# A change to a kernel

A Trainium2 kernel in Tile. Each change is traced through the code before it is run; then its result is given, and at the end why.

## The inputs

From the reference program:

~~~python
D_MODEL = 2048
BATCH = 1
SEQ = 256
DEPTH = 1
CHUNK = 64
Q_BLOCK = 128
SB_HEAD_DIM = 128
SB_WIDTH = D_MODEL // 4
SB_HEADS = SB_WIDTH // SB_HEAD_DIM
FOX_HEAD_DIM = 128
FOX_WIDTH = D_MODEL // 4
FOX_HEADS = FOX_WIDTH // FOX_HEAD_DIM
RWKV_HEAD_DIM = 64
RWKV_WIDTH = D_MODEL // 2
RWKV_HEADS = RWKV_WIDTH // RWKV_HEAD_DIM
DECAY_LORA = 64
AAA_LORA = 64
GATE_LORA = 160
RWKV_IN = 3 * RWKV_WIDTH + DECAY_LORA + AAA_LORA + GATE_LORA
N_BRANCHES = 3
N_IN = 3 * SB_WIDTH + 3 * FOX_WIDTH + FOX_HEADS + RWKV_IN + N_BRANCHES * D_MODEL
D_FF = 4 * D_MODEL
RMS_EPS = 1e-6
RWKV_GN_EPS = 64e-5
kernel_name = 'hybrid_sb_fox_rwkv7_block'
_drawn_inputs = setup_inputs
def setup_inputs(seed: int = 0) -> dict:
    key = jax.random.key(seed)
    ks = jax.random.split(key, 24)
    L, D = DEPTH, D_MODEL
    def nrm(k, shape, scale):
        return jax.random.normal(k, shape, jnp.float32) * scale
    return {
        'x': nrm(ks[0], (BATCH, SEQ, D), 1.0),
        'norm_mix_pre': 1.0 + nrm(ks[1], (L, D), 0.05),
        'norm_mix_post': 1.0 + nrm(ks[2], (L, D), 0.05),
        'norm_mlp_pre': 1.0 + nrm(ks[3], (L, D), 0.05),
        'norm_mlp_post': 1.0 + nrm(ks[4], (L, D), 0.05),
        'w_in': nrm(ks[5], (L, D, N_IN), D ** -0.5),
        'b_forget': 1.0 + nrm(ks[6], (L, FOX_HEADS), 0.5),
        'rwkv_mu': jax.random.uniform(ks[7], (L, RWKV_IN), jnp.float32),
        'rwkv_w0': nrm(ks[8], (L, RWKV_WIDTH), 0.5),
        'rwkv_w_up': nrm(ks[9], (L, DECAY_LORA, RWKV_WIDTH), 0.5 * DECAY_LORA ** -0.5),
        'rwkv_a0': nrm(ks[10], (L, RWKV_WIDTH), 0.1),
        'rwkv_a_up': nrm(ks[11], (L, AAA_LORA, RWKV_WIDTH), 0.5 * AAA_LORA ** -0.5),
        'rwkv_g_up': nrm(ks[12], (L, GATE_LORA, RWKV_WIDTH), GATE_LORA ** -0.5),
        'rwkv_k_k': 0.85 + nrm(ks[13], (L, RWKV_WIDTH), 0.05),
        'rwkv_k_a': 1.0 + nrm(ks[14], (L, RWKV_WIDTH), 0.05),
        'rwkv_r_k': nrm(ks[15], (L, RWKV_HEADS, RWKV_HEAD_DIM), 0.1),
        'rwkv_ln_w': 1.0 + nrm(ks[16], (L, RWKV_WIDTH), 0.05),
        'rwkv_ln_b': nrm(ks[17], (L, RWKV_WIDTH), 0.01),
        'w_branch_a': nrm(ks[18], (L, SB_WIDTH, D), SB_WIDTH ** -0.5),
        'w_branch_b': nrm(ks[19], (L, FOX_WIDTH, D), FOX_WIDTH ** -0.5),
        'w_branch_c': nrm(ks[20], (L, RWKV_WIDTH, D), RWKV_WIDTH ** -0.5),
        'w_out': nrm(ks[21], (L, D, D), D ** -0.5),
        'w_mlp_up': nrm(ks[22], (L, D, D_FF), D ** -0.5),
        'w_mlp_down': nrm(ks[23], (L, D_FF, D), D_FF ** -0.5),
    }
def setup_inputs(seed=0):
    import zlib
    import numpy as np
    out = dict(_drawn_inputs(seed))
    spreads = {}
    factors = {'rwkv_k_k': 52.361, 'rwkv_ln_w': 2.799, 'rwkv_ln_b': 25.048}
    for name, (base, spread) in spreads.items():
        noise = np.random.default_rng([zlib.crc32(name.encode()), seed]).standard_normal(out[name].shape)
        drawn = base * np.exp(spread * noise) if base else spread * noise
        out[name] = __import__('jax').numpy.asarray(drawn.astype(out[name].dtype))
    for name, factor in factors.items():
        out[name] = (out[name] * factor).astype(out[name].dtype)
    return out
~~~

## The kernel

This version passes the check below. Parts that the changes do not touch are left out, as marked.

~~~python
import itertools
import math
from contextlib import ExitStack
import numpy as np
import concourse.bass as bass
import concourse.tile as tile
from concourse import mybir
from concourse._compat import with_exitstack
F32 = mybir.dt.float32
F32R = mybir.dt.float32r
AF = mybir.ActivationFunctionType
ALU = mybir.AluOpType
AX = mybir.AxisListType
PSUM = bass.MemoryType.PSUM
T = 256
D = 2048
KT = 16
# ... lines 18 to 35 left out
for _n, _w in (("ident", 128), ("ones", 128), ("bones", 128), ("trig", 128), ("cen", 128),
# ... lines 37 to 42 left out
def hybrid_block(ctx, tc, xt, x, gains, params, consts, lora, gup, wst, out):
    nc = tc.nc
    V, A, G, PE = nc.vector, nc.scalar, nc.gpsimd, nc.tensor
# ... lines 46 to 52 left out
    def nm(s):
        uid[0] += 1
        return f"{s}_{uid[0]}"
    def gps():
        return pg.tile([128, 512], F32, tag="gps", name=nm("gps"), bufs=4)
    def mps():
        return pm.tile([128, 512], F32, tag="mps", name=nm("mps"), bufs=4)
# ... lines 60 to 73 left out
    def CR(name):
        c0 = CC[name][0] - 128
        return cr[:, c0:c0 + 128]
    def twice(o, w, hi, lo):
        PE.matmul(o, w, hi, start=True, stop=False)
        PE.matmul(o, w, lo, start=False, stop=True)
    def P(name, i=0, r=slice(0, 128)):
        return par[r, PC[name] + i:PC[name] + i + 1]
    done = {}
# ... lines 83 to 88 left out
    def step():
        if mix[0] is None or fin[0] or (wait[0] is not None and wait[0] not in done):
# ... lines 91 to 97 left out
        if isinstance(r, tuple):
# ... lines 99 to 102 left out
            if r[0] == "stage":
                hold[0] = r[2] if len(r) > 2 else 2.0
            return r[0] != "stage"
# ... lines 106 to 131 left out
    def wsplit(raw, n=None, now=True):
# ... lines 133 to 135 left out
        wq.append((hi, lo))
        low = lambda: V.tensor_tensor(lo, raw, hi.bitcast(F32), ALU.subtract)
# ... lines 138 to 145 left out
    def gemm(ps, hi, lo, pks, first, last, tick=lambda: None):
# ... lines 147 to 157 left out
        ps = gps()
# ... lines 159 to 162 left out
    def tok(pks, lag=1, mid=(), cols=((0, 512),), pre=None):
        ps = [gps(), gps()]
# ... lines 165 to 173 left out
        for k0 in range(0, n, 2):
# ... lines 175 to 177 left out
            if k0 >= n - 2 * lag:
                prod(hl, k0, 0)
                kept.append((hl, k0))
# ... lines 181 to 193 left out
        for a, b in cols:
            for i, (hl, k0) in enumerate(kept):
# ... lines 196 to 205 left out
    def split(src, dst, scale=None):
        if scale is None:
            A.activation(dst[:, 0:T], src, AF.Copy)
            V.tensor_tensor(dst[:, T:], src, dst[:, 0:T].bitcast(F32), ALU.subtract)
        else:
            ins = A.activation(dst[:, 0:T], src, AF.Copy, scale=scale)
            V.scalar_tensor_tensor(dst[:, T:], src, scale, dst[:, 0:T].bitcast(F32), ALU.mult, ALU.subtract)
# ... lines 213 to 216 left out
        A.activation(y, t, AF.Exp, scale=-0.5)
# ... lines 218 to 224 left out
    rp = p1.enter_context(tc.tile_pool(name="rp", bufs=1))
# ... lines 226 to 228 left out
        return rp.tile([128, T], F32, tag="g1", name=nm("g1"), bufs=21)
    z = tmp()
    G.memset(z, 0.0)
# ... lines 232 to 235 left out
    G.memset(dum, 0.0)
# ... lines 237 to 263 left out
    for i, v in enumerate((CE, GN_EPS, -0.5, 0.5)):
        G.memset(cst[:, i:i + 1], v)
# ... lines 266 to 270 left out
    ps = mps()
# ... lines 272 to 275 left out
    def xsplit(k):
        if k < 6:
            u = rp.tile([128, 512], F32R, tag="BK", name=nm("xpk"), bufs=8)
        elif k < 11:
            u = rp.tile([128, 512], F32R, tag="AX", name=nm("xpk"), bufs=5)
# ... lines 281 to 283 left out
        xpk.append(u)
# ... lines 285 to 307 left out
    def part(u, q, lo):
        hi, raw = w[u, q][0], rawq[u, q]
        if lo:
            V.tensor_tensor(w[u, q][1], raw, hi.bitcast(F32), ALU.subtract)
# ... lines 312 to 376 left out
    side.append(lambda: const(ones, consts[:, 128:128 + NR]))
    side.append(rounded)
    side.append(lambda: const(con, consts[:, 128 + NR:]))
    wpos[0] = 8
    def norm():
        ps = mps()
# ... lines 383 to 395 left out
    def column():
        ps = mps()
# ... lines 398 to 410 left out
    for h, n in enumerate((0, 0, 0, 0, 1, 3, 4, 3)):
        ps = qb[h] if h < 4 else unit(xpk)
        qk.append(g1())
# ... lines 414 to 425 left out
    def few():
        wz.append(rp.tile([128, KT, 64], F32, tag="m", name="wz", bufs=4))
# ... lines 428 to 432 left out
    side.append(few)
    done["sbq"], done["sbk"] = qk[:4], qk[4:]
    def sb_mix():
        yield ("need", "sb")
        q, k, v = done["sbq"], done["sbk"], done["sbv"]
# ... lines 438 to 441 left out
        for h in range(4):
            ps = mps()
# ... lines 444 to 446 left out
            yield ("stage", 0.1, 0.0) if h == 1 else 0.1
        for hp in range(2):
            hs = slice(2 * hp, 2 * hp + 2)
            V.tensor_scalar(m0[:, hs], z[:, hs], 0.0, None, ALU.min)
            V.scalar_tensor_tensor(t[:, hs], m0[:, hs], 2.0, z[:, hs], ALU.mult, ALU.subtract)
            A.activation(t[:, hs], t[:, hs], AF.Exp)
            yield 2.0
        A.activation(t, t, AF.Ln, bias=1.0)
        for hp in range(2):
            hs = slice(2 * hp, 2 * hp + 2)
            V.tensor_tensor(t[:, hs], m0[:, hs], t[:, hs], ALU.subtract)
            V.tensor_tensor(z[:, hs], t[:, hs], z[:, hs], ALU.subtract)
            for h in (2 * hp, 2 * hp + 1):
                for c in (0, 256):
                    G.tensor_tensor(z[:, h, c:c + 128], z[:, h, c:c + 128], C("mst"), ALU.mult)
            yield ("stage", 1.8, 2 + 6 * hp)
        for hp in range(2):
            hs = slice(2 * hp, 2 * hp + 2)
            for l in (zh, zl):
                l.append(rp.tile([128, 2, 384], F32R, tag="m", name=nm("zs"), bufs=4))
            A.activation(zh[hp], z[:, hs], AF.Copy)
            V.tensor_tensor(zl[hp], z[:, hs], zh[hp].bitcast(F32), ALU.subtract)
            yield ("stage", 0.9, 2)
        for hp in range(2):
            ps = mps()
            o = ps.rearrange("p (a b) -> p a b", a=2)
            PE.matmul(o, CR("trig"), zh[hp][:, :, 0:256], start=True, stop=False)
            PE.matmul(o, CR("trig"), zl[hp][:, :, 0:256], start=False, stop=False)
            PE.matmul(o[:, :, 128:256], CR("ones"), zh[hp][:, :, 256:384], start=False, stop=False)
            PE.matmul(o[:, :, 128:256], CR("ones"), zl[hp][:, :, 256:384], start=False, stop=True)
# ... lines 477 to 479 left out
        ps = mps()
        for hp in range(2):
            twice(ps[:, 256 * hp:256 * hp + 256].rearrange("p (a b) -> p a b", a=2), CR("trig"),
# ... lines 483 to 485 left out
        for hp in range(2):
            hs = slice(2 * hp, 2 * hp + 2)
            A.activation(m0[:, hs], m0[:, hs], AF.Exp)
            for h in (2 * hp, 2 * hp + 1):
                for c in (0, 256):
                    G.tensor_tensor(m0[:, h, c:c + 128], m0[:, h, c:c + 128], C("mst"), ALU.mult)
            yield ("stage", 0.2, 1 + 8 * hp)
        out = []
        for h in range(4):
            ps = mps()
# ... lines 496 to 499 left out
            out.append(y)
            yield 0.35
        done["ya"] = out
    def fox_mix():
        yield ("need", "fox")
        q, k, v, f = done["foxq"], done["foxk"], done["foxv"], done["zz"]
# ... lines 506 to 514 left out
        V.scalar_tensor_tensor(lf, m0, 2.0, lf, ALU.mult, ALU.subtract)
        A.activation(lf, lf, AF.Exp)
        A.activation(lf, lf, AF.Ln, bias=1.0)
        V.tensor_tensor(m0, m0, lf, ALU.subtract)
        G.memset(one, 1.0)
# ... lines 520 to 524 left out
        V.tensor_tensor(ls[R, 1, :], lf, ls[R, 0, :].bitcast(F32), ALU.subtract)
        yield ("stage", 3.0, 4)
        ps = mps()
# ... lines 528 to 533 left out
        for hp in range(2):
            ps = mps()
# ... lines 536 to 540 left out
        for h in range(4):
            ps = mps()
            PE.matmul(ps[:, 0:128], q[h][:, 0:128], k[h][:, 0:128], start=True, stop=True)
            PE.matmul(ps[:, 128:384], q[h][:, 128:256], k[h], start=True, stop=True)
            V.scalar_tensor_tensor(w[:, h, 0:128], ps[:, 0:128], ATT_SCALE, cb[:, h, 0:128], ALU.mult, ALU.subtract)
            V.scalar_tensor_tensor(w[:, h, 128:384], ps[:, 128:384], ATT_SCALE, cb[:, h, :], ALU.mult, ALU.subtract)
# ... lines 547 to 551 left out
        V.tensor_reduce(mx[:, 0:4], w[:, :, 0:128], AX.X, ALU.max)
        V.tensor_reduce(mx[:, 4:8], w[:, :, 128:384], AX.X, ALU.max)
# ... lines 554 to 559 left out
        yield ("stage", 0.1)
        V.reciprocal(ri, su)
        for h in range(4):
            V.tensor_scalar(w[:, h, 0:128], w[:, h, 0:128], ri[:, h:h + 1], None, ALU.mult)
            V.tensor_scalar(w[:, h, 128:384], w[:, h, 128:384], ri[:, 4 + h:5 + h], None, ALU.mult)
            yield ("stage" if h == 3 else "go", 0.4, 3)
        for hp in range(2):
            for h in (2 * hp, 2 * hp + 1):
                ps = mps()
# ... lines 569 to 571 left out
            yield ("stage", 0.2)
        out = []
        for hp in range(2):
            for h in (2 * hp, 2 * hp + 1):
                ps = mps()
# ... lines 577 to 580 left out
                out.append(y)
            yield ("stage", 0.8)
        done["yb"] = out
    def narrow():
        ps = gps()
# ... lines 586 to 589 left out
    def shift(ps, i, dst, n=128):
        b, t = tmp(), tmp()
        zp = rp.tile([128, T + 1], F32, tag="zp", name=nm("zp"), bufs=2)
        G.memset(zp[:, 0:1], 0.0)
# ... lines 594 to 603 left out
    def rwkv_lora():
        yield ("need", "lora")
        xl, sy, zz = done["zx"], done["zy"], done["zz"]
# ... lines 607 to 614 left out
        for t, src in ((xs, xl), (ss, sy)):
            A.activation(t[:, 0, :], src, AF.Copy)
            V.tensor_tensor(t[:, 1, :], src, t[:, 0, :].bitcast(F32), ALU.subtract)
        st = rp.tile([96, T], F32R, name="st")
        A.activation(st, zz[0:96], AF.Copy)
        V.tensor_tensor(st[64:96], zz[64:96], st[64:96].bitcast(F32), ALU.subtract)
        done["xl"], done["sy"], done["sz"] = xs, ss, st
        yield 2.4
    def pair(tag="AX", bufs=5):
        return rp.tile([128, 2, T], F32R, tag=tag, name=nm("hl"), bufs=bufs)
    def heads(ps, hi, lo):
        twice(ps, CR("bones"), *(t.rearrange("p a b -> p (a b)") for t in (hi, lo)))
    def rwkv_half(hf):
        PR = range(4 * hf, 4 * hf + 4)
        xl, sy, sz = done["xl"], done["sy"], done["sz"]
# ... lines 630 to 637 left out
        for i2 in range(2):
            hi, lo = pair(), pair()
            for i, p in enumerate(PR[2 * i2:2 * i2 + 2]):
                yield ("need", f"k{p}")
                kx[p] = done[f"k{p}"]
                s = tmp()
                A.activation(s, kx[p], AF.Square, scale=P("kk", p))
                A.activation(hi[:, i, :], s, AF.Copy)
                V.tensor_tensor(lo[:, i, :], s, hi[:, i, :].bitcast(F32), ALU.subtract)
            hls.append((hi, lo))
            yield 0.8
        A.activation(lor[0], lraw, AF.Copy)
        V.tensor_tensor(lor[1], lraw, lor[0].bitcast(F32), ALU.subtract)
        yield ("stage", 0.8, 3)
        pss = []
        for hi, lo in hls:
            pss.append(mps())
            heads(pss[-1], hi, lo)
        sc, sqs = B6[:, 4:6, :], []
        for i2, ps in enumerate(pss):
            sq = rp.tile([128, 2, T], F32, tag="AX", name=nm("sq"), bufs=5)
            V.tensor_scalar(sq, ps.rearrange("p (a b) -> p a b", a=2), 1e-24, None, ALU.max)
            A.activation(B6[:, 2 * i2:2 * i2 + 2, :], sq, AF.Ln, scale=float(2.0 ** 20))
            sqs.append(sq)
        yield ("stage", 1.0, 1)
        A.activation(B6[:, 0:2, :], B6[:, 0:2, :], AF.Exp, scale=-0.5)
        A.activation(B6[:, 2:4, :], B6[:, 2:4, :], AF.Exp, scale=-0.5)
        yield ("stage", 0.1, 1)
        for i2, sq in enumerate(sqs):
            ri = B6[:, 2 * i2:2 * i2 + 2, :]
            V.tensor_scalar(ri, ri, 1024.0, None, ALU.mult)
            V.tensor_tensor(sc, ri, ri, ALU.mult)
            yield 1.2
            V.tensor_tensor(sc, sc, sq, ALU.mult)
            V.tensor_scalar(sc, sc, -0.5, 1.5, ALU.mult, ALU.add)
            V.tensor_tensor(ri, ri, sc, ALU.mult)
            yield 1.9
        SC = rp.tile([128, 32, 128], F32, tag="SC", name=nm("SC"), bufs=1)
        At, Bt, Kt, Xt, bon = {}, {}, {}, {}, {}
        ecol = rp.tile([128, 4, 4], F32, tag="ecol", name=nm("ecol"), bufs=2)
        kps, low = {}, []
        def gates(i, p):
            if i % 2 == 0:
                low[:] = mps(), mps()
                for u in range(2):
                    c = 128 * (i + u)
                    for n, (a, b) in enumerate(((0, 0), (0, 1), (1, 0))):
                        for o, r in zip(low, (slice(0, 64), slice(64, 128))):
                            PE.matmul(o[:, T * u:T * u + T], lor[a][r, c:c + 128], xl[r, b, :], start=n == 0,
                                      stop=n == 2)
            ps, ps2 = (o[:, T * (i % 2):T * (i % 2) + T] for o in low)
            lw = rp.tile([128, T], F32, tag="lw", name=nm("lw"), bufs=1)
            c = rp.tile([128, T], F32, tag="cs", name=nm("cs"), bufs=1)
            th = rp.tile([128, T], F32, tag="tha", name=nm("tha"), bufs=1)
            em = rp.tile([128, T], F32, tag="em", name=nm("em"), bufs=1)
            ep = rp.tile([128, 4, 65], F32, tag="ep", name=nm("ep"), bufs=1)
            A.activation(lw, ps, AF.Tanh, scale=0.5, bias=wah[:, p:p + 1])
            A.activation(th, ps2, AF.Tanh, scale=0.5, bias=wah[:, 8 + p:9 + p])
            A.activation(lw, lw, AF.Identity, scale=CE, bias=cst[:, 0:1])
            V.tensor_tensor_scan(c, C("scan"), lw, 0.0, ALU.mult, ALU.add)
            yield ("stage", 0.7, 0.7)
            c4 = c.rearrange("p (c t) -> p c t", c=4)
            G.memset(ep[:, :, 0:1], 1.0)
            A.activation(ep[:, :, 1:65], c4, AF.Exp)
            A.activation(em, c, AF.Exp, scale=-1.0)
            G.tensor_copy(ecol[:, i, :], ep[:, :, 64])
            kp = g1()
            A.activation(kp, th, AF.Identity, scale=wah[:, 16 + p:17 + p], bias=oka[:, p:p + 1])
            V.tensor_tensor(kp, kp, kx[p], ALU.mult)
            kn[p] = rp.tile([128, T], F32, tag="kkr", name=nm("kkr"), bufs=1)
            V.scalar_tensor_tensor(kn[p], kx[p], P("kk", p), rin[i], ALU.mult, ALU.mult)
            V.scalar_tensor_tensor(th, th, 1.0, em, ALU.add, ALU.mult)
            At[p] = rp.tile([128, 4, 128], F32, tag="AX", name=nm("At"), bufs=5)
            Bt[p] = rp.tile([128, 4, 128], F32, tag="BK", name=nm("Bt"), bufs=8)
            kn4 = kn[p].rearrange("p (c t) -> p c t", c=4)
            G.tensor_tensor(Bt[p][:, :, 0:64], kn4, ep[:, :, 0:64], ALU.mult)
            V.scalar_tensor_tensor(At[p][:, :, 0:64], kn4, -0.5, th.rearrange("p (c t) -> p c t", c=4),
                                   ALU.mult, ALU.mult)
            V.tensor_tensor(At[p][:, :, 64:128], kp.rearrange("p (c t) -> p c t", c=4),
                            em.rearrange("p (c t) -> p c t", c=4), ALU.mult)
            yield 2.8
            yield ("need", f"r{p}")
            r = done[f"r{p}"]
            G.tensor_tensor(Bt[p][:, :, 64:128], r.rearrange("p (c t) -> p c t", c=4), ep[:, :, 1:65], ALU.mult)
            V.scalar_tensor_tensor(kp, r, P("rk", p), kp, ALU.mult, ALU.mult)
            t = kps[p] = pair("BK", 8)
# ... lines 724 to 734 stand in the diff
                for h in range(2):
                    hr = slice(64 * h, 64 * h + 64)
                    PE.matmul(pss[h][:, cc * 128:cc * 128 + 128], At[p][hr, cc, :], Bt[p][hr, cc, :],
                              start=True, stop=True)
            psk = mps()
            for cc in range(4):
# ... lines 741 to 746 stand in the diff
                                C("scm").unsqueeze(1).to_broadcast([128, 4, 128]), ALU.mult)
            Kt[p] = rp.tile([128, 4, 128], F32, tag="BK", name=nm("Kt"), bufs=8)
# ... lines 749 to 776 stand in the diff
        tp = rp.tile([64, T], F32, tag="kkr", name=nm("tp"), bufs=1)
        Tf = Ti.rearrange("p a b -> p (a b)")
        G.memset(Tf, 0.0)
        G.memset(Tf[:, 0:1024:33], 1.0)
        for b in range(2):
            br = slice(32 * b, 32 * b + 32)
            for c in (slice(0, 16), slice(16, 32)):
                V.transpose(out=U[br, c], in_=SC[br, :, 32 * b:32 * b + 32][:, :, c].rearrange("s l t -> s t l"))
                yield 1.0
        for s in range(31):
            n, m = 31 - s, s + 1
            t3 = tp[:, 0:n * m].rearrange("p (a b) -> p a b", a=n)
            V.tensor_tensor(t3, U[:, s + 1:32, s:s + 1].to_broadcast([64, n, m]),
                            Ti[:, s:s + 1, 0:m].to_broadcast([64, n, m]), ALU.mult)
            V.tensor_tensor(Ti[:, s + 1:32, 0:m], Ti[:, s + 1:32, 0:m], t3, ALU.add)
            yield 0.25 + n * m * 2.1e-3
        TW = rp.tile([64, 32, 32], F32, tag="b6", name=nm("TW"), bufs=1)
        for c in (slice(0, 16), slice(16, 32)):
            V.transpose(out=TW[0:32, :, c].rearrange("t l i -> t i l"), in_=Ti[0:32, :, c].rearrange("l t i -> l i t"))
            yield 1.0
        for b in range(2):
            br = slice(32 * b, 32 * b + 32)
            for c in (slice(0, 16), slice(16, 32)):
                V.transpose(out=SC[br, :, 32 * b:32 * b + 32][:, :, c].rearrange("i l t -> i t l"), in_=Ti[br, c])
                yield ("stage", 1.0, 0.5 + 3 * b * (c.start > 0))
        ps = mps()
        for j in range(32):
            PE.matmul(ps[32 * (j % 4):32 * (j % 4) + 32, j // 4 * 32:j // 4 * 32 + 32], SC[0:32, j, 32:64],
                      TW[0:32, j, :], start=True, stop=True)
        for g in range(4):
            A.activation(TW[32:64, g:32:4, :], ps[32 * g:32 * g + 32, 0:256].rearrange("p (a b) -> p a b", a=8), AF.Copy)
        yield ("stage", 0.2, 3)
        ps = mps()
        for j in range(32):
            PE.matmul(ps[32 * (j % 4):32 * (j % 4) + 32, j // 4 * 32:j // 4 * 32 + 32], TW[32:64, j, :],
                      SC[32:64, j, 32:64], start=True, stop=True)
        for g in range(4):
            A.activation(SC[0:32, g:32:4, 32:64], ps[32 * g:32 * g + 32, 0:256].rearrange("p (a b) -> p a b", a=8),
                         AF.Copy)
        yield ("stage", 0.2, 2)
        Pb = rp.tile([128, 4, 128], F32, tag="Pb", name=nm("Pb"), bufs=1)
        G.memset(Pb, 0.0)
        y = {p: g1() for p in PR}
        HC = (slice(0, 64), slice(64, 128))
        for c in range(4):
            sls = [[i * 8 + h * 4 + c for h in range(2)] for i in range(4)]
            co = [slice(64 * i, 64 * i + 64) for i in range(4)]
            psr = mps()
            if c:
                for i, p in enumerate(PR):
                    for hc in HC:
                        PE.matmul(psr[hc, co[i]], Bt[p][:, c, 0:64], Pb[:, i, hc], start=i == 0, stop=False,
                                  skip_group_check=True)
            for i, p in enumerate(PR):
                for h, hc in enumerate(HC):
                    PE.matmul(psr[hc, co[i]], SC[:, sls[i][h], 0:64], Xt[p][:, c, hc],
                              start=c == 0 and i == 0, stop=True, skip_group_check=True)
            rhs = rp.tile([64, 4, 128], F32, tag="rh", name=nm("rh"), bufs=1)
            for hc in HC:
                A.activation(rhs[:, :, hc], psr[hc, 0:T].rearrange("p (a b) -> p a b", a=4), AF.Copy)
            yield ("stage", 0.9, 1)
            pso = [mps(), mps()]
            for i in range(4):
                for h, hc in enumerate(HC):
                    PE.matmul(pso[i // 2][hc, co[i]], SC[0:64, sls[i][h], 0:64], rhs[:, i, hc], start=True, stop=True)
            for i, p in enumerate(PR):
                for hc in HC:
                    if i < 2:
                        V.tensor_copy(Xt[p][0:64, c, hc], pso[0][hc, co[i]])
                    else:
                        A.activation(Xt[p][0:64, c, hc], pso[1][hc, co[i]], AF.Copy)
            yield ("stage", 0.9, 1)
            psy = mps()
            if c:
                for i, p in enumerate(PR):
                    for hc in HC:
                        PE.matmul(psy[hc, co[i]], Pb[:, i, hc], Bt[p][:, c, 64:128], start=i == 0, stop=False,
                                  skip_group_check=True)
            if c < 3:
                psp = mps()
                for i, p in enumerate(PR):
                    for hc in HC:
                        PE.matmul(psp[hc, co[i]], Kt[p][:, c, hc], Xt[p][:, c, hc], start=True, stop=True)
            for i, p in enumerate(PR):
                for h, hc in enumerate(HC):
                    PE.matmul(psy[hc, co[i]], Xt[p][:, c, hc], SC[:, sls[i][h], 64:128],
# ... lines 863 to 870 left out
            for i, p in enumerate(PR):
                A.activation(y[p][:, c * 64:c * 64 + 64], psy[:, co[i]], AF.Copy)
            yield ("stage", 1.5, 1.7)
        for i2 in range(2):
            gq = rp.tile([128, 2, T], F32, tag="gup", name=nm("gup"), bufs=1)
            cs = slice(128 * PR[2 * i2], 128 * PR[2 * i2] + T)
# ... lines 877 to 880 left out
            gs, gt = pair(), pair("BK", 8)
            A.activation(gs[:, 0, :], gq[:, 0, :], AF.Copy)
            V.tensor_tensor(gs[:, 1, :], gq[:, 0, :], gs[:, 0, :].bitcast(F32), ALU.subtract)
            A.activation(gt[0:96, 0, :], gq[0:96, 1, :], AF.Copy)
            V.tensor_tensor(gt[32:64, 0, :], gq[32:64, 1, :], gt[32:64, 0, :].bitcast(F32), ALU.subtract)
            B6 = rp.tile([128, 6, T], F32, tag="b6", name=nm("gn"), bufs=1)
            var, ri, sc = B6[:, 0:2, :], B6[:, 2:4, :], B6[:, 4:6, :]
            for i in range(2):
                A.activation(sc[:, i, :], y[PR[2 * i2 + i]], AF.Square)
            hi, lo = pair(), pair()
            A.activation(hi, sc, AF.Copy)
            V.tensor_tensor(lo, sc, hi.bitcast(F32), ALU.subtract)
            yield ("stage", 0.1, 2.5)
            ps = mps()
            heads(ps, hi, lo)
            psg = [mps(), mps()]
            for i in range(2):
                o, c = psg[i][:, 0:T], slice(128 * i, 128 * i + 128)
                for n, (a, b) in enumerate(((0, 0), (0, 1), (1, 0))):
# ... lines 900 to 902 left out
            yield ("stage", 0.1, 0)
            for _ in power(ri, var, sc):
                yield ("stage", 0.1, 1)
            newton(ri, var, sc)
            yield 2.2
            for i in range(2):
                p = PR[2 * i2 + i]
# ... lines 910 to 922 left out
    def vtok(sb):
        vs = []
        for tt, ps in enumerate(tok(xpk if sb else upk)):
# ... lines 926 to 930 left out
            vs.append(v)
        return vs
    for br in ("sb", "fox"):
        for s in ("q", "k"):
# ... lines 935 to 937 left out
            for h in range(4):
# ... lines 939 to 941 left out
                lst.append(t)
            done[br + s] = lst
        done[br + "v"] = vtok(br == "sb")
        done[br] = True
        for i, nme, n in ((0, "zx", 128), (1, "zy", 128)) if br == "fox" else ((2, "zz", 36),):
# ... lines 947 to 950 left out
            done[nme] = z
    done["lora"] = True
    for hf in range(2):
        for s, mo in (("k", MU_K), ("r", MU_R), ("v", MU_V)):
            for p in range(4 * hf, 4 * hf + 4):
# ... lines 956 to 958 left out
                done[f"{s}{p}"] = d
    while "yb" not in done:
        assert step() or not fin[0]
    ya, yb = done["ya"], done["yb"]
    def gate(tag="th", bufs=3):
        ths = []
        for ps in tok(upk):
            th = rp.tile([128, 512], F32, tag=tag, name=nm("th"), bufs=bufs)
            A.activation(th, ps, AF.Tanh, scale=0.5)
            ths.append(th)
        return ths
    def branch(ys, ths, m, first, pre=None):
        for tt, ps in enumerate(tok(ys, pre=pre)):
# ... lines 972 to 979 left out
    for g in range(4):
# ... lines 981 to 983 left out
        ms.append(m)
# ... lines 985 to 991 left out
    each.append(cut)
# ... lines 993 to 1002 left out
    def turn(g, j):
        ps = mps()
# ... lines 1005 to 1028 left out
    def rstd_of(ss, eps, sums):
        if sums is None:
            sums = cpool.tile([128, 1], F32, name=nm("ssum"))
            V.tensor_reduce(sums, ss[:, 0:3], AX.X, ALU.add)
# ... lines 1033 to 1036 left out
        G.tensor_tensor(r, r, cst[:, 2:3], ALU.pow)
# ... lines 1038 to 1043 left out
    for c in range(0, D, 512):
        for tt in range(2):
            loads.append(lambda tt=tt, c=c: nc.sync.dma_start(out=x1[tt][:, c:c + 512],
# ... lines 1047 to 1051 left out
    def add_mixed(tt, c, w):
        V.scalar_tensor_tensor(x1[tt][:, c:c + w], mg[tt][:, c:c + w], r2[tt], x1[tt][:, c:c + w], ALU.mult, ALU.add)
        G.dma_start(out=out[128 * tt:128 * tt + 128, c:c + w], in_=x1[tt][:, c:c + w])
# ... lines 1055 to 1061 left out
    def more(now=True):
        n = wpos[0]
        low = wsplit(wraw(), n, now)
        uw.append(wq.pop())
        return low
    def turn(tt, b):
        trs[tt, b] = mps()
# ... lines 1069 to 1071 left out
    def cut(tt, *bs):
        for low in range(2):
            for b in bs:
                for i in range(4):
                    k = 4 * b + i
                    if len(upk2) == k:
                        upk2.append(pk())
                    hi, lo = (upk2[k][:, c + 128 * tt:c + 128 * tt + 128] for c in (0, T))
                    src = trs[tt, b][:, 128 * i:128 * i + 128]
                    if low:
                        V.scalar_tensor_tensor(lo, src, P("g3", k), hi.bitcast(F32), ALU.mult, ALU.subtract)
# ... lines 1083 to 1099 left out
    for g in range(4):
# ... lines 1101 to 1107 left out
        for tt, ps in enumerate(itertools.chain(lead, wo) if g == 0 else tok(mpk, 6, mid) if g == 3 else tok(mpk)):
            A.activation(junk(), ps, AF.Square, accum_out=ss2[:, tt, g:g + 1])
            if g == 3:
                r2.append(rstd_of(ss2[:, tt, :], EPS, sum2[tt]))
            V.tensor_tensor(mg[tt][:, gs], ps, g2[g], ALU.mult)
            if g == 2:
                sum2.append(rstd_of(ss2[:, tt, :], EPS, None))
# ... lines 1115 to 1195 left out
    def up(j):
        ps = [None]
        def run(hl, half):
# ... lines 1199 to 1201 left out
            if half:
                posts.append(lambda: hidden(j, ps[0]))
# ... lines 1204 to 1206 left out
    def forms(m):
        h = hid.pop(m)
        s = p3.tile([128, 4, 128], F32, tag="sfm", name=nm("sfm"), bufs=1)
        V.tensor_tensor(s[:, 0:2], h[:, 0:4:2], h[:, 3:4].to_broadcast([128, 2, 128]), ALU.subtract)
        V.tensor_tensor(s[:, 2], h[:, 0], s[:, 1], ALU.add)
        V.tensor_tensor(s[:, 3], s[:, 2], h[:, 1], ALU.subtract)
# ... lines 1213 to 1215 left out
        V.tensor_tensor(lo[:, 0:3], h[:, 0:3], hi[:, 0:3].bitcast(F32), ALU.subtract)
        V.tensor_tensor(lo[:, 3:7], s, hi[:, 3:7].bitcast(F32), ALU.subtract)
        fmh[m], fml[m] = hi, lo
    def down(q, sb):
# ... lines 1220 to 1225 left out
        def prep(f, d):
            def add(a, b):
                V.tensor_tensor(R[d, a], R[d, a], R[d, b], ALU.add)
            def dma_add(a, b):
                G.dma_start(out=R[d, a], in_=R[d, b], accum_op=ALU.add)
# ... lines 1231 to 1241 left out
        def run(f, d, hl):
            if d == d0:
                Q[f] = gps() if f in (3, 7, 1) else mps()
# ... lines 1245 to 1252 left out
        def acc(y, p, op=ALU.add):
            sums.append(lambda: V.tensor_tensor(y, y, p, op))
        def first(y, p, op=ALU.add):
            if q == 0:
                sums.append(lambda: A.activation(y, p, AF.Copy, scale=1.0 if op == ALU.add else -1.0))
            else:
                acc(y, p, op)
        def post(f):
            if f == 3:
                first(y12, Q[3], ALU.subtract)
            elif f == 1:
                first(y11, Q[1])
            elif f == 6:
                v = vx["v"] = junk()
                posts.append(lambda: A.activation(v, Q[6], AF.Copy))
                acc(v, Q[1], ALU.subtract)
                acc(y12, v)
                acc(v, Q[7], ALU.subtract)
# ... lines 1271 to 1273 left out
            elif f == 5:
                acc(y12, Q[5], ALU.subtract)
                acc(y22, Q[5], ALU.subtract)
            elif f == 4:
                first(y21, Q[4])
                acc(y21, vx["v"], ALU.subtract)
# ... lines 1280 to 1292 left out
    def split3(m):
        h = hid.pop(m)
        for i in range(2):
# ... lines 1296 to 1299 left out
            V.tensor_tensor(t[:, T:].rearrange("p (s t) -> p s t", s=2), src, hi.bitcast(F32), ALU.subtract)
            hp[2 * m + i] = t
    def later(m):
        f = forms if m < 2 * LAST else split3
        return (None, lambda _: posts.append(lambda: f(m)), 0)
# ... lines 1305 to 1337 left out
    for q in range(len(SIZES)):
        for sb in range(2):
            for d, F in enumerate(down(q, sb)):
# ... lines 1341 to 1351 left out
    work.append((None, lambda _: first3(), 0))
# ... lines 1353 to 1361 left out
    def back(tt, c):
        x1b[tt, c] = pk().bitcast(F32)
        with tc.issue_after(rawdma[0].ins):
            G.dma_start(out=x1b[tt, c], in_=out[128 * tt:128 * tt + 128, 512 * c:512 * c + 512])
    def moment(tt, c):
        A.activation(junk(), x1b[tt, c], AF.Square, accum_out=ss3[:, tt, c:c + 1])
        if c == 3:
            e = cpool.tile([128, 2], F32, name=nm("eps4"))
            V.tensor_reduce(e[:, 0:1], ss3[:, tt, :], AX.X, ALU.add)
# ... lines 1371 to 1373 left out
            eps4.append(e[:, 1:2])
# ... lines 1375 to 1386 left out
    for g in range(3):
        ahead[0] = 3 if g else 2
        gs = slice(512 * g, 512 * g + 512)
        for tt, ps in enumerate(tok(hp)):
# ... lines 1391 to 1394 left out
            if g == 2:
                e = cpool.tile([128, 1], F32, name=nm("ssum"))
                V.tensor_reduce(e, ss4[:, tt, 0:3], AX.X, ALU.add)
                V.tensor_scalar(e, e, eps4[tt], None, ALU.add)
                sum4.append(e)
# ... lines 1400 to 1403 left out
    def root(tt):
        V.tensor_scalar(sum4[tt], sum4[tt], float(D), None, ALU.mult)
        G.tensor_tensor(yl[tt][:, 512:513], sum4[tt], cst[:, 3:4], ALU.pow)
# ... lines 1407 to 1412 left out
    def factor(tt):
        r4 = cpool.tile([128, 1], F32, name=nm("rs"))
        G.tensor_tensor(r4, last4[:, tt, 1:2], cst[:, 2:3], ALU.pow)
# ... lines 1416 to 1489 left out
def _consts():
    i = np.arange(128)
    same = (i[:, None] // 64 == i[None, :] // 64)
    c = {
# ... lines 1494 to 1499 left out
        "cen": np.eye(128) - same / 64.0,
# ... lines 1501 to 1535 left out
def kernel(**inputs):
# ... lines 1537 to 1540 left out
    for name, a in _arrays(inputs).items():
        a = np.ascontiguousarray(a)
        arrays[f"in_{name}_dram"] = a
        args.append(nc.dram_tensor(f"in_{name}_dram", a.shape, mybir.dt.from_np(a.dtype),
                                   kind="ExternalInput").ap())
    args.append(nc.dram_tensor("out_0_dram", (T, D), F32, kind="ExternalOutput").ap())
# ... lines 1547 to 1551 left out
~~~

## The check

Each version is built for the chip and then run in the instruction-level simulator with its race detector on. The run must end, and the outputs must be finite and agree with the reference within bounds. A version can fail by a data race, a semaphore race, a deadlock, NaN or inf, wrong values, a read of memory that it has not written, or a refusal by the build. The simulator fills memory that was never written with NaN and refuses most reads of bytes that still belong to an earlier tile. Tile gives a tile its slot at its first write; tiles of one tag take their slots in the order in which the code first writes them, while other ready work may be reordered; a deadlock over slots is found when the kernel is built.

## Change 1, to the kernel above

~~~diff
--- before.py
+++ after.py
@@ -724,11 +724,28 @@
             A.activation(t[:, 0, :], kp, AF.Copy)
             V.tensor_tensor(t[:, 1, :], kp, t[:, 0, :].bitcast(F32), ALU.subtract)
             yield 1.4
+        vs = {}
+        def centre(p):
+            t = vs[p] = pair()
+            A.activation(t[:, 0, :], done[f"v{p}"], AF.Copy)
+            V.tensor_tensor(t[:, 1, :], done[f"v{p}"], t[:, 0, :].bitcast(F32), ALU.subtract)
+        def centred(p, ps):
+            for c2 in range(2):
+                for n in range(2):
+                    PE.matmul(ps[:, 128 * c2:128 * c2 + 128], vs[p][:, n, c2 * 128:c2 * 128 + 128], CR("cen"),
+                              start=n == 0, stop=n == 1)
+            Xt[p] = rp.tile([128, 4, 128], F32, tag="AX", name=nm("Xt"), bufs=5)
+            G.memset(Xt[p][0:64], 0.0)
+            for b in range(2):
+                A.activation(Xt[p][64:128, b:4:2, :],
+                             ps[64 * b:64 * b + 64, 0:T].rearrange("p (c t) -> p c t", c=2), AF.Copy)
         for i, p in enumerate(PR):
             for j in ((0, 1), (2, 3), (), ())[i]:
                 yield from gates(j, PR[j])
             yield ("need", f"v{p}")
-            yield ("stage", 0.4, 2.5 if i == 0 else 0)
+            if i == 3:
+                centre(p)
+            yield ("stage", 0.4 if i < 3 else 0.8, 2.5 if i == 0 else 0)
             v, kp = done[f"v{p}"], kps[p]
             pss = [mps(), mps()]
             for cc in range(4):
@@ -741,6 +758,8 @@
                 PE.transpose(psk[:, cc * 128:cc * 128 + 128], At[p][:, cc, :], C("ident"))
             psb = mps()
             twice(psb[:, 0:T], CR("bones"), kp[:, 0, :], kp[:, 1, :])
+            if i:
+                centred(PR[i - 1], psb[:, T:])
             for h in range(2):
                 s0 = i * 8 + h * 4
                 V.tensor_tensor(SC[:, s0:s0 + 4, :], pss[h].rearrange("p (c t) -> p c t", c=4),
@@ -749,28 +768,10 @@
             A.activation(Kt[p], psk.rearrange("p (c t) -> p c t", c=4), AF.Copy)
             bon[p] = g1()
             V.tensor_tensor(bon[p], psb[:, 0:T], v, ALU.mult)
-            yield ("stage", 1.9, 3.5 if i == 0 else 2.0)
-        vs = []
-        for p in PR:
-            t = pair()
-            A.activation(t[:, 0, :], done[f"v{p}"], AF.Copy)
-            V.tensor_tensor(t[:, 1, :], done[f"v{p}"], t[:, 0, :].bitcast(F32), ALU.subtract)
-            vs.append(t)
-        yield ("stage", 1.7, 3)
-        pss = [mps(), mps()]
-        for i in range(4):
-            for c2 in range(2):
-                o = 256 * (i % 2) + 128 * c2
-                for n in range(2):
-                    PE.matmul(pss[i // 2][:, o:o + 128], vs[i][:, n, c2 * 128:c2 * 128 + 128], CR("cen"),
-                              start=n == 0, stop=n == 1)
-        for i, p in enumerate(PR):
-            Xt[p] = rp.tile([128, 4, 128], F32, tag="AX", name=nm("Xt"), bufs=5)
-            G.memset(Xt[p][0:64], 0.0)
-            for b in range(2):
-                A.activation(Xt[p][64:128, b:4:2, :],
-                             pss[i // 2][64 * b:64 * b + 64, 256 * (i % 2):256 * (i % 2) + 256]
-                             .rearrange("p (c t) -> p c t", c=2), AF.Copy)
+            if i < 3:
+                centre(p)
+            yield ("stage", 2.3 if i < 3 else 1.9, 3.5 if i == 0 else 2.0)
+        centred(PR[3], mps()[:, 0:T])
         yield ("stage", 0.2, 1)
         U = rp.tile([64, 32, 32], F32, tag="b6", name=nm("U"), bufs=1)
         Ti = rp.tile([64, 32, 32], F32, tag="Ti", name=nm("Ti"), bufs=1)
~~~

### Trace

1. The diff, hunk by hunk.
 - Hunk 1 adds a dict `vs`. `centre(p)` writes a `pair()` of tag `AX` (5 slots, 2·256·4 = 2048 B each) from `done["v{p}"]`. `centred(p, ps)` does four matmuls against `CR("cen")`, allocates `Xt[p]` in tag `AX`, does one Pool memset of partitions 0:64 and two ACT copies into 64:128. At i == 3, `centre(p)` runs before the yield.
 - Hunk 2: for i ≥ 1, `centred(PR[i - 1], psb[:, T:])` uses columns 256:512 of the bank holding the `bones` sum.
 - Hunk 3: for i < 3, `centre(p)` runs after `bon[p]`. The old `vs` block, its two `mps()` tiles and the old `Xt` loop go. `centred(PR[3], mps()[:, 0:T])` closes the phase. The costs in the yields change.

2. Does each new read have its writer?
 - i=0: `centre(PR[0])` writes vs0.
 - i=1: `centred(PR[0])` reads vs0, then `centre(PR[1])` writes vs1.
 - i=2: vs1 is read, vs2 is written.
 - i=3: vs3 is written before the yield, vs2 is read in the body, and vs3 is read after the loop.
 - The v tiles are guarded by `yield ("need", f"v{p}")`, which stands before both forms of `centre`. `PR` is a range, so `PR[i - 1]` indexes it. Every key exists in time.

3. Are the indices of `centred` the old ones? The output for c2 is at columns 128·c2, with tokens on partitions. Chunk 2·c2+b therefore sits at partitions 64b:64b+64, columns 128·c2. The copy takes `ps[64 * b:64 * b + 64, 0:T]` as "p (c t)" with c=2 into `Xt[p][64:128, b:4:2, :]`: for b=0 chunks 0 and 2, for b=1 chunks 1 and 3. With `ps = psb[:, T:]`, column 0 means 256 of the tile, and 256+256 = 512 ends at the bank's edge. The old code used 256·(i%2) for the same purpose. The values and the hi/lo split are unchanged.

4. Can the `AX` tag with 5 slots run dry? First writes in code order, after the two `sq` tiles (last read in the `sc` loop):
 - At0, At1 (gates 0 and 1), then At2, At3, since i=1 runs `gates(2)` and `gates(3)`. vs0 is written between them, after body i=0.
 - After body i=0, At0 has had its last read, in `PE.transpose(psk...)`. Live: At1, vs0, then At2, At3 = 4.
 - Body i=1: At1's last reads stand before `centred`, and so do vs0's before the memset of Xt0. Then vs1: live Xt0, vs1, At2, At3 = 4.
 - Body i=2: Xt1 is written with At2 and vs1 already read; then vs2: live Xt0, Xt1, vs2, At3 = 4.
 - i=3: vs3 makes 5. The body reads At3 (pss, psk) and vs2, and only then comes Xt2: Xt0, Xt1, vs3, Xt2 = 4. Xt3 after the loop makes 5.
 No first write waits for a release that stands after it, so no cycle arises here.

5. Might another `AX` tile be held across this, say from the left-out lines 607-614 or 630-637? Those lines are not printed. The earlier phase already holds four pairs in `hls` until `heads`, so at most one more could be resident. In that case vs3 waits for At3's or vs2's last read. Those are PE reads that depend on pss, psk and psb, not on vs3. The PE's work on At3 needs PSUM slots whose earlier readers are in body i=2, so it can proceed ahead of vs3 and no printed line makes a circle. The later `pair()` calls for gs, hi and lo come after the Xt reads of the chunk loop, as before.

6. `BK` and `g1` tags: the orders of Bt, kps and Kt stay. `bon[p] = g1()` still precedes the centre read of v for i < 3; at i=3 the read moves earlier. v tiles are released earlier than before, so no new waiting is created.

7. PSUM slots, tag `mps`, 4 of one bank each. Body i uses pss[0], pss[1], psk, psb = 4. The upper half of psb adds no tile. psb now lives until both `bon` and the two Xt copies are done. The Xt copies wait for an `AX` slot, which was free by step 4. The next `low[:] = mps(), mps()` then waits only for reads that stand before it. At the end one tile is taken instead of two.

8. Does the centred group harm the bones sum in the same bank? `twice` issues hi with start and lo with stop in columns 0:256. The first centred matmul then has `start=n == 0` and clears the bits of the whole 2 KiB bank over the four quadrants. The Trainium skill's PSUM page says that only bits go, not data. The bones sum is complete by then, since matmuls start and complete in program order, and nothing accumulates there later. For c2=1 the start clears c2=0's bits, also after its stop. `gates` already does this with two u halves of one bank, then reads both.

9. Could the scheduler put a centred start between the hi and lo of `twice`? Both matmuls of `twice` read one tile `kp`, and the bank is one tile, so its writes are kept in queue order on the tensor engine. The order written is hi, lo, centred.

10. Two engines now read psb: `V.tensor_tensor(bon[p], psb[:, 0:T], v, ALU.mult)` on VectorE and the two `A.activation` copies on ScalarE. On the PSUM page any two engines on one bank and quadrant collide, reads included. Is this ordered? It lies within one tile, and Tile serialises any pair of two engines on the same bank of one tensor, so a wait is produced. The same holds for the ScalarE copies against the tensor engine's writes.

11. Is psb's upper half ever read unwritten? At i=0 `if i:` skips `centred`, and `bon` reads only 0:T. For i ≥ 1 four matmuls fill 256:512 completely before the copies. For the last call columns 0:256 of a fresh tile are filled and only those are read.

12. Operand rules. Pool touches only `Xt[p][0:64]`, in SBUF. The ACT copies read PSUM starting at partitions 0 and 64 and write from partition 64, as the removed lines did. The F32R pairs and `CR("cen")` are the same operands as before. No tile of a new tag or size appears, so SBUF does not grow.

13. The removed block's ordering: Xt had followed all vs matmuls. The chunk loop's matmuls read Xt[p] after the memset and the copies through tile dependencies, and step 2 gives all four Xt before that loop. `Xt[p][0:64]` is zero until `V.tensor_copy` or the ACT copy overwrites it per chunk, which no new line disturbs. The names `t` and `vs` are local to the nested functions or this half.

14. Weighing: no certain fault appears. The riskiest new access is the shared bank psb, with a start after the bones sum and then two reading engines. It is closed by the stop in `twice` ahead of the centred start, and by the same-bank serialisation inside one tile. Slot pressure in `AX` peaks at 5 of 5 and is closed by the At3 reads standing before Xt2. The remaining doubt is the unseen residents of `AX` and the scheduling of other mixers. The forecast is a pass.

Verdict before the run: it passes the check (chance of passing: 88 in 100).

### Result

The version passed the check. It also gave the right result on a Trainium2 chip.

## Why change 1 passed

A near version read memory that it had not written, or went out of bounds:

~~~text
RuntimeError: Attempt to read data for sbuf tensor Xt_572_2876 (id: 523) accessed memory that's potentially conflicting with
  - At_449_2338 (line 710, id: 417)
~~~

From that version to this one:

~~~diff
--- before.py
+++ after.py
@@ -736,4 +736,5 @@
                               start=n == 0, stop=n == 1)
             Xt[p] = rp.tile([128, 4, 128], F32, tag="AX", name=nm("Xt"), bufs=5)
+            G.memset(Xt[p][0:64], 0.0)
             for b in range(2):
                 A.activation(Xt[p][64:128, b:4:2, :],
~~~

The easiest break is the zeroed half of `Xt[p]`. The copies in `centred` fill only `Xt[p][64:128, ...]`. In the chunk loop the first product, `PE.matmul(psr[hc, co[i]], SC[:, sls[i][h], 0:64], Xt[p][:, c, hc], ...)`, streams all 128 partitions. Only later does `V.tensor_copy(Xt[p][0:64, c, hc], ...)`, or its ScalarE twin, write partitions 0:64 for that chunk. Until then the only writer of those bytes is `G.memset(Xt[p][0:64], 0.0)`. The change removes that line from the old loop and sets it again inside `centred`, before any reader.

The near version differs by that line alone. Its message says that a read of `Xt_572_2876` met bytes of `At_449_2338`. Both tiles use tag `AX`, so the slot had held an `At`, and without the memset the lower half still belonged to it. The reader is likely the `psr` matmul, since the message does not name the instruction. The deciding rule, that most reads of bytes still belonging to an earlier tile are refused, comes from the stated check and the message.

The other risk, the centred groups in the upper half of `psb`, is closed by `twice` ending before the next start. The PSUM page says a start clears bits, not data. Tile serialises two engines on one bank of one tile.

This version also ran right on the chip; the near version on a chip is not run.

The trace in hindsight. Step 13 carried the deciding point, `Xt[p][0:64]` "is zero until" the per-chunk copies overwrite it, but gave it one clause. It did not say that the `psr` matmul reads all 128 partitions first, and step 14 ranked `psb` as the riskiest access instead.

Step 4 is false in "Xt3 after the loop makes 5". By that step's own counting, which drops a `vs` tile once its matmuls have read it, vs3 is gone and the live tiles are Xt0 to Xt3, which is 4. The peak of 5 stands at vs3: Xt0, Xt1, At3, vs2, vs3.

Step 5 rested on left-out lines about other `AX` residents; the pass settles that the build found no slot deadlock. The chip result supports the sharing of `psb`.

To carry over. When a change moves the setup of a tile that is filled only in part and then read over all its partitions by a matmul, check that the memset of the remaining partitions moved with it and stands before the first full read, above all where the tag reuses slots.
